# Re-timing of the expert-row units among the stages of the dense front, on ScalarE, VectorE and TensorE

A Trainium2 kernel in raw Bass, reviewed for correctness before it was run.

## The reference

~~~python
import math
import jax, jax.numpy as jnp
from jax import lax
import numpy as np
D_MODEL = 1024
BATCH = 1
SEQ = 1024
DEPTH = 1
MEM_LEN = 256
MLA_HEADS = 8
QK_NOPE_DIM = 64
QK_ROPE_DIM = 32
V_HEAD_DIM = 64
Q_LORA_RANK = 384
KV_LORA_RANK = 256
MLA_OUT = MLA_HEADS * V_HEAD_DIM
CONV_GROUPS = 8
CONV_DIM = 512
CONV_WIDTH = 3
GROUP_DIM = 64
MIX_WIDTH = MLA_OUT + CONV_DIM
IN_PROJ_COLS = Q_LORA_RANK + KV_LORA_RANK + QK_ROPE_DIM + 3 * CONV_DIM
ROPE_THETA = 10000.0
Q_BLOCK = 128
X_HEADS = 4
X_HEAD_DIM = D_MODEL // X_HEADS
PEER_HEADS = 8
PEER_KEYS = 128
PEER_EXPERTS = PEER_KEYS * PEER_KEYS
PEER_QDIM = 128
PEER_TOPK = 16
PEER_BLOCK = 128
EPS = 1e-6
kernel_name = 'hybrid_mla_shortconv_memxattn_peer'
def rmsnorm(t, g):
    tf = t.astype(jnp.float32)
    tf = tf * lax.rsqrt(jnp.mean(tf * tf, axis=-1, keepdims=True) + EPS)
    return (tf * g.astype(jnp.float32)).astype(t.dtype)
def rope_tables(positions, dim, dtype):
    inv = ROPE_THETA ** (-jnp.arange(0, dim, 2, dtype=jnp.float32) / dim)
    ang = positions.astype(jnp.float32)[..., None] * inv
    return jnp.cos(ang).astype(dtype), jnp.sin(ang).astype(dtype)
def apply_rope(t, cos, sin):
    half = t.shape[-1] // 2
    t1, t2 = t[..., :half], t[..., half:]
    return jnp.concatenate([t1 * cos - t2 * sin, t2 * cos + t1 * sin], axis=-1)
def mla_branch(c_q, c_kv, k_rope_raw, cos, sin, g_q, w_uq, g_kv, w_ukv):
    B, S, _ = c_q.shape
    q = (rmsnorm(c_q, g_q) @ w_uq).reshape(B, S, MLA_HEADS, QK_NOPE_DIM + QK_ROPE_DIM)
    q_nope = q[..., :QK_NOPE_DIM]
    q_rope = apply_rope(q[..., QK_NOPE_DIM:], cos[:, :, None, :], sin[:, :, None, :])
    kv = (rmsnorm(c_kv, g_kv) @ w_ukv).reshape(B, S, MLA_HEADS, QK_NOPE_DIM + V_HEAD_DIM)
    k_nope = kv[..., :QK_NOPE_DIM]
    v = kv[..., QK_NOPE_DIM:]
    k_rope = apply_rope(k_rope_raw, cos, sin)
    scale = 1.0 / math.sqrt(QK_NOPE_DIM + QK_ROPE_DIM)
    kpos = jnp.arange(S)
    def block(i):
        start = i * Q_BLOCK
        qn = lax.dynamic_slice_in_dim(q_nope, start, Q_BLOCK, axis=1)
        qr = lax.dynamic_slice_in_dim(q_rope, start, Q_BLOCK, axis=1)
        s = (jnp.einsum('bqhd,bkhd->bhqk', qn, k_nope)
             + jnp.einsum('bqhd,bkd->bhqk', qr, k_rope)).astype(jnp.float32) * scale
        qpos = start + jnp.arange(Q_BLOCK)
        mask = kpos[None, :] <= qpos[:, None]
        s = jnp.where(mask[None, None], s, -jnp.inf)
        p = jax.nn.softmax(s, axis=-1).astype(v.dtype)
        return jnp.einsum('bhqk,bkhd->bqhd', p, v)
    o = lax.map(block, jnp.arange(S // Q_BLOCK))
    return jnp.transpose(o, (1, 0, 2, 3, 4)).reshape(B, S, MLA_OUT)
def short_conv_branch(gate_b, gate_c, hx, conv_w):
    z = gate_c * hx
    zc = lax.conv_general_dilated(
        z, conv_w[:, None, :].astype(z.dtype), window_strides=(1,),
        padding=[(CONV_WIDTH - 1, 0)], dimension_numbers=('NWC', 'WIO', 'NWC'),
        feature_group_count=CONV_DIM)
    return gate_b * zc
def mixer_block(xn, cos, sin, w_in, g_q, w_uq, g_kv, w_ukv, conv_w, g_out, w_o):
    B, S, _ = xn.shape
    proj = xn @ w_in
    o1 = Q_LORA_RANK
    o2 = o1 + KV_LORA_RANK
    o3 = o2 + QK_ROPE_DIM
    o4 = o3 + CONV_DIM
    o5 = o4 + CONV_DIM
    y_mla = mla_branch(proj[..., :o1], proj[..., o1:o2], proj[..., o2:o3],
                       cos, sin, g_q, w_uq, g_kv, w_ukv)
    y_conv = short_conv_branch(proj[..., o3:o4], proj[..., o4:o5], proj[..., o5:], conv_w)
    y = jnp.concatenate([y_mla, y_conv], axis=-1).reshape(B, S, MIX_WIDTH // GROUP_DIM, GROUP_DIM)
    y = rmsnorm(y, g_out.reshape(MIX_WIDTH // GROUP_DIM, GROUP_DIM)).reshape(B, S, MIX_WIDTH)
    return y @ w_o
def memory_xattn(hn, memn, w_xq, w_xkv, w_xo):
    B, S, D = hn.shape
    M = memn.shape[1]
    q = (hn @ w_xq).reshape(B, S, X_HEADS, X_HEAD_DIM)
    kv = (memn @ w_xkv).reshape(B, M, 2, X_HEADS, X_HEAD_DIM)
    k, v = kv[:, :, 0], kv[:, :, 1]
    s = jnp.einsum('bshd,bmhd->bhsm', q, k).astype(jnp.float32) / math.sqrt(X_HEAD_DIM)
    p = jax.nn.softmax(s, axis=-1).astype(v.dtype)
    o = jnp.einsum('bhsm,bmhd->bshd', p, v).reshape(B, S, D)
    return o @ w_xo
def peer_ffn(hn, w_pq, sub_keys, u_experts, v_experts):
    B, S, D = hn.shape
    T = B * S
    xt = hn.reshape(T, D)
    q = (xt @ w_pq).reshape(T, PEER_HEADS, 2, PEER_QDIM // 2)
    s = jnp.einsum('thcd,hcnd->thcn', q, sub_keys).astype(jnp.float32)
    s_top, i_top = lax.top_k(s, PEER_TOPK)
    cand_s = (s_top[:, :, 0, :, None] + s_top[:, :, 1, None, :]).reshape(T, PEER_HEADS, PEER_TOPK * PEER_TOPK)
    cand_i = (i_top[:, :, 0, :, None] * PEER_KEYS + i_top[:, :, 1, None, :]).reshape(T, PEER_HEADS, PEER_TOPK * PEER_TOPK)
    best_s, best_pos = lax.top_k(cand_s, PEER_TOPK)
    experts = jnp.take_along_axis(cand_i, best_pos, axis=-1)
    gates = jax.nn.softmax(best_s, axis=-1).astype(hn.dtype)
    nb = T // PEER_BLOCK
    def block(args):
        xb, eb, gb = args
        u_sel = jnp.take(u_experts, eb, axis=0)
        a = jax.nn.gelu(jnp.einsum('td,thkd->thk', xb, u_sel)) * gb
        v_sel = jnp.take(v_experts, eb, axis=0)
        return jnp.einsum('thk,thkd->td', a, v_sel)
    out = lax.map(block, (xt.reshape(nb, PEER_BLOCK, D),
                          experts.reshape(nb, PEER_BLOCK, PEER_HEADS, PEER_TOPK),
                          gates.reshape(nb, PEER_BLOCK, PEER_HEADS, PEER_TOPK)))
    return out.reshape(B, S, D)
def setup_inputs(seed: int = 0) -> dict:
    key = jax.random.key(seed)
    ks = iter(jax.random.split(key, 32))
    f32 = jnp.float32
    def nrm(shape, scale):
        return jax.random.normal(next(ks), shape, f32) * scale
    def gain(shape):
        return 1.0 + 0.02 * jax.random.normal(next(ks), shape, f32)
    L = DEPTH
    x = jax.random.normal(next(ks), (BATCH, SEQ, D_MODEL), f32)
    mem = jax.random.normal(next(ks), (BATCH, MEM_LEN, D_MODEL), f32)
    offs = jax.random.randint(next(ks), (BATCH, 1), 0, 1024, dtype=jnp.int32)
    positions = offs + jnp.arange(SEQ, dtype=jnp.int32)[None, :]
    return {
        'x': x,
        'mem': mem,
        'positions': positions,
        'g_mix': gain((L, D_MODEL)),
        'w_in': nrm((L, D_MODEL, IN_PROJ_COLS), D_MODEL ** -0.5),
        'g_q': gain((L, Q_LORA_RANK)),
        'w_uq': nrm((L, Q_LORA_RANK, MLA_HEADS * (QK_NOPE_DIM + QK_ROPE_DIM)), Q_LORA_RANK ** -0.5),
        'g_kv': gain((L, KV_LORA_RANK)),
        'w_ukv': nrm((L, KV_LORA_RANK, MLA_HEADS * (QK_NOPE_DIM + V_HEAD_DIM)), KV_LORA_RANK ** -0.5),
        'conv_w': nrm((L, CONV_WIDTH, CONV_DIM), CONV_WIDTH ** -0.5),
        'g_out': gain((L, MIX_WIDTH)),
        'w_o': nrm((L, MIX_WIDTH, D_MODEL), MIX_WIDTH ** -0.5),
        'g_x': gain((L, D_MODEL)),
        'g_mem': gain((L, D_MODEL)),
        'w_xq': nrm((L, D_MODEL, D_MODEL), D_MODEL ** -0.5),
        'w_xkv': nrm((L, D_MODEL, 2 * D_MODEL), D_MODEL ** -0.5),
        'w_xo': nrm((L, D_MODEL, D_MODEL), D_MODEL ** -0.5),
        'g_ffn': gain((L, D_MODEL)),
        'w_pq': nrm((L, D_MODEL, PEER_HEADS * PEER_QDIM), D_MODEL ** -0.5),
        'sub_keys': nrm((L, PEER_HEADS, 2, PEER_KEYS, PEER_QDIM // 2), (PEER_QDIM // 2) ** -0.5),
        'u_experts': nrm((L, PEER_EXPERTS, D_MODEL), D_MODEL ** -0.5),
        'v_experts': nrm((L, PEER_EXPERTS, D_MODEL), PEER_HEADS ** -0.5),
        'g_final': gain((D_MODEL,)),
    }
def reference(x, mem, positions, g_mix, w_in, g_q, w_uq, g_kv, w_ukv, conv_w, g_out, w_o,
              g_x, g_mem, w_xq, w_xkv, w_xo, g_ffn, w_pq, sub_keys, u_experts, v_experts, g_final):
    cos, sin = rope_tables(positions, QK_ROPE_DIM, x.dtype)
    h = x
    for l in range(DEPTH):
        h = h + mixer_block(rmsnorm(h, g_mix[l]), cos, sin, w_in[l], g_q[l], w_uq[l],
                            g_kv[l], w_ukv[l], conv_w[l], g_out[l], w_o[l])
        h = h + memory_xattn(rmsnorm(h, g_x[l]), rmsnorm(mem, g_mem[l]),
                             w_xq[l], w_xkv[l], w_xo[l])
        h = h + peer_ffn(rmsnorm(h, g_ffn[l]), w_pq[l], sub_keys[l], u_experts[l], v_experts[l])
    return rmsnorm(h, g_final)
_drawn_inputs = setup_inputs
def setup_inputs(seed=0):
    import zlib
    import numpy as np
    out = dict(_drawn_inputs(seed))
    spreads = {}
    factors = {'g_q': 3.173, 'g_out': 2.716, 'g_x': 8.0, 'g_mem': 8.0, 'g_ffn': 22.886, 'g_final': 7.96}
    for name, (base, spread) in spreads.items():
        noise = np.random.default_rng([zlib.crc32(name.encode()), seed]).standard_normal(out[name].shape)
        drawn = base * np.exp(spread * noise) if base else spread * noise
        out[name] = __import__('jax').numpy.asarray(drawn.astype(out[name].dtype))
    for name, factor in factors.items():
        out[name] = (out[name] * factor).astype(out[name].dtype)
    return out
~~~

## The kernel before

This version passed the check below.

Parts that the change does not touch are left out, as marked.

~~~python
import math
from contextlib import ExitStack
import concourse.bass as bass
from concourse import mybir
F32 = mybir.dt.float32
BF16 = mybir.dt.bfloat16
U32 = mybir.dt.uint32
I32 = mybir.dt.int32
ALU = mybir.AluOpType
ACT = mybir.ActivationFunctionType
AX_X = mybir.AxisListType.X
P = 128
SEQ = 1024
D = 1024
KT = D // P
BLOCKS = SEQ // P
MEM = 256
HEADS = 8
NOPE, ROPE, VDIM = 64, 32, 64
HALF = ROPE // 2
QK = NOPE + ROPE
QRANK, KVRANK = 384, 256
QT, KVT = QRANK // P, KVRANK // P
LT = QT + KVT
CONV = 512
TAPS = 3
GROUPS, GDIM = 16, 64
XHEADS, XDIM = 4, 256
PHEADS, PKEYS, PDIM = 8, 128, 64
TOPK = 16
EXPERTS = PHEADS * TOPK
EPS = 1e-6
NEG = -1e30
LOWEST = -3e38
ROUNDER = 1.5 * 2 ** 23
TURN_PARTS = (6.28125, 0.0019350051879882812, 2 * math.pi - 6.28125 - 0.0019350051879882812)
PI_BELOW = 3.1415925
HALFC = 512
HB = 2
NG = BLOCKS // HB
GT = HB * P
HH = HB * HEADS
WRING = 4
HSLOTS = 3
WCHUNK = 2048
RING = 6
RECTS = [(0, 1, 16), (1, 1, 8), (2, 2, 5), (4, 4, 3), (8, 8, 1)]
CAND = sum(ni * nj for _, ni, nj in RECTS)
PAIRS = SEQ * TOPK * PHEADS // P // 2
BLOCK_PAIRS = EXPERTS // 2
RR = 8
OWN, ROWS_A_TURN = 3, 4
DIAGS = 4
HHALF = PHEADS // 2
LEAD = 16
PARTS = [(0, 0, 1), (0, 1, 1), (0, 2, 2), (0, 4, 4)] + [(b, hd, HHALF) for b in range(1, BLOCKS) for hd in (0, HHALF)]
PART_AT = {(b * EXPERTS + hd * TOPK) // 2: n for n, (b, hd, _) in enumerate(PARTS)}
PARTS_BEFORE = [sum(first < b for first, *_ in PARTS) for b in range(BLOCKS + 1)]
ROOM = {"x": 3, "xT": 1, "c": 3, "kr": 1, "gc": 3, "hx": 3, "gb": 3, "q": 1, "kv": 1, "qT": 1, "head": 1, "oT": 1,
        "wo": 3, "hT": 2, "xq": 2, "xs": 1, "pT": 2, "ox": 1, "cb": 2, "nT": 2, "pq": 3, "ps": 1}
FEWER = {"x": 3, "gc": 1, "hx": 1, "gb": 1, "wo": 1, "pT": 1, "nT": 2, "oT": 1, "ps": 1}
FIRST_UNITS = 13
ROOMS = [dict((stage, 0) for stage in ROOM)] + [dict((stage, n - (FEWER.get(stage, 0) if g == 1 else 0)) for stage, n in ROOM.items()) for g in range(1, NG)]
STAGES = [("x", 1), ("xT", 2 * HB), ("c", 3), ("kr", 1), ("gc", 2), ("hx", 2), ("gb", 2), ("q", 2 * HB), ("kv", 2 * HB),
          ("qT", 2 * HB), ("head", HH + 4), ("oT", HB), ("wo", 2 * HB), ("hT", 1), ("xq", 2 * HB), ("xs", 2 * HB), ("pT", 1),
          ("ox", 2 * HB), ("cb", 2 * HB),
          ("nT", 1), ("pq", 4), ("ps", 2 * HB)]
HALVED = ("head", "wo", "pT", "cb", "nT", "pq", "ps")
def halved_pairs():
    pairs, unit = set(), FIRST_UNITS
    for g in range(1, NG):
        for stage, jobs in STAGES:
            n = jobs * ROOMS[g][stage]
            if stage in HALVED:
                pairs.update(range(unit - 1, unit + n - 1))
            unit += n
    return pairs
HALVED_PAIRS = halved_pairs()
ROWS = SEQ * EXPERTS // P
OWNED = [n % ROWS_A_TURN < OWN and not (n // 2 in HALVED_PAIRS and n % 2) for n in range(ROWS)]
OWN_BEFORE = [sum(OWNED[:n]) for n in range(ROWS + 1)]
ADDED_BEFORE = [n - OWN_BEFORE[n] for n in range(ROWS + 1)]
POOL_CONSTS = 23
LATENTS = [(0, 2), (2, 1), (3, 2)]
G_MIX, G_Q, G_KV, G_OUT, G_X, G_MEM = 0, KT, KT + QT, KT + QT + KVT, 2 * KT + QT + KVT, 3 * KT + QT + KVT
G_COLS = 4 * KT + QT + KVT
# ... lines 87 to 100 left out
C_CQ, C_CKVR, C_CONV, C_UQ, C_UKV, C_HEAD, C_O, C_XQ, C_XK, C_XV, C_XO, C_PQ, C_KEYS = 0, 2, 4, 10, 12, 13, 16, 20, 24, 25, 26, 30, 32
CHUNKS = 35
HRING = 4
KEY_PARTS = 2
KEY_CHUNKS = 2 * KEY_PARTS
LATE_XW, LATE_WO, LATE_XQ = 4, 20, 22
LATE_STEPS = [4] * LATE_XW + [1] * (LATE_WO - LATE_XW)
LATE_ENDS = [sum(LATE_STEPS[:f + 1]) for f in range(LATE_WO)]
LATE_AT_TURN = [1, 1, 1, 1, 2, 1, 2, 1, 2, 1, 2, 1] + [2, 2, 2, 1, 1, 1, 1, 0]
# ... lines 110 to 113 left out
def bank_jobs():
# ... lines 115 to 119 left out
    for g in range(NG):
# ... lines 121 to 126 left out
        add("c", 3, "A")
        add("kr", 1, "A")
        add("gc", 2, "A")
        add("ss", 1, "A")
        add("hx", 2, "D")
        add("gb", 2, "D")
        for b in range(HB + 1):
            if b < HB:
# ... lines 135 to 137 left out
            if b:
                some("qT", (2 * b - 2, 2 * b - 1), "A")
                some("kT", (2 * b - 2, 2 * b - 1), "A")
        add("oT", HB, "D")
        if g == 0:
            for stage, at, who in (("wo", (0, 2), "D"), ("hT", (0, 1), "D"), ("xqb", (0, 1), "A"), ("xs", (0, 2), "A"), ("pT", (0, 1), "A"),
                                   ("oxb", (0, 1), "A"), ("cb", (0, 2), "D"), ("hT", (2, 3), "D"), ("nT", (0, 1), "A"),
                                   ("pqb", (0,), "A"), ("ps", (0, 1), "A"), ("xqb", (3,), "A"), ("xs", (1, 3), "A"),
                                   ("pT", (2, 3), "A"), ("oxb", (2, 3), "A"), ("cb", (1, 3), "D"), ("nT", (2, 3), "A"),
                                   ("pqb", (1,), "A"), ("ps", (4, 5), "A"), ("pq", (2, 3), "A"), ("ps", (2, 3, 6, 7), "A")):
                some(stage, at, who)
            continue
        add("wo", 2 * HB, "D")
        add("hT", 2 * HB, "D")
        add("xq", 2 * HB, "A")
        add("xs", 2 * HB, "A")
        add("pT", 2 * HB, "A")
        add("ox", 2 * HB, "A")
        add("cb", 2 * HB, "D")
        add("nT", 2 * HB, "A")
        for j in range(2):
            some("pq", (2 * j, 2 * j + 1), "A")
            some("ps", [4 * b + 2 * j + c for b in range(HB) for c in range(2)], "A")
    return jobs
JOBS = bank_jobs()
JOB = {(part, stage, i): n for n, (part, stage, i, _) in enumerate(JOBS)}
EMPTIER = [who for *_, who in JOBS]
COUNT = [EMPTIER[:n + 1].count(who) for n, who in enumerate(EMPTIER)]
# ... lines 166 to 187 left out
CHUNK_LAST = chunk_last_jobs()
# ... lines 189 to 195 left out
CHUNK_IN = chunk_arrivals()
# ... lines 197 to 206 left out
TURNS = turn_counts()
KB = 1024
FIRST_BYTE = 16512
LAST_BYTE = 229344
def layer_kernel(nc, w, out):
    ctx = ExitStack()
    with ctx:
# ... lines 214 to 217 left out
        def sem(name):
            return ctx.enter_context(nc.semaphore(name))
        def dram(name, shape):
            return nc.dram_tensor(name, shape, F32, kind="Internal").ap()
# ... lines 222 to 296 left out
        T = own("T", [P, KT, GT])
# ... lines 298 to 335 left out
        ps = ctx.enter_context(nc.psum_tensor("ps", [P, 8, HALFC], F32))
# ... lines 337 to 572 left out
        def _(pool):
# ... lines 574 to 597 left out
            for n in range(BLOCKS * EXPERTS):
# ... lines 599 to 611 left out
                else:
                    pool.wait_ge(ax_set, ADDED_BEFORE[m + 1])
                pool.indirect_dma_start(out=rows[n % RR][:], out_offset=None, in_=w["experts"][:, :],
                                        in_offset=bass.IndirectOffsetOnAxis(ap=idx[:, b % 2, k:k + 1], axis=0))\
                    .then_inc(rows_in[n % RR], 16)
        @block.scalar
        def _(act):
# ... lines 619 to 651 left out
                                           scale=gate[:, b % 2, k:k + 1]).then_inc(av_set, 1)
                            if OWNED[n]:
                                m = OWN_BEFORE[n]
                                if m >= DIAGS:
                                    act.wait_ge(mm_set, m - DIAGS + 1)
                                act.drain()
                                act.activation(diag[:, m % DIAGS, :], ident[:], ACT.Copy,
                                               scale=weight[:, p % 4, r:r + 1]).then_inc(diag_set, 1)
                    if p + 1 in PART_AT:
                        exp_gates(PART_AT[p + 1])
                    yield
            def memory_keys():
                for part in range(KEY_PARTS):
                    filled(act, "m", "kv", 2 * part)
                    act.copy(xkT[:, 4 * part:4 * part + 2, :], bank("m", "kv", 2 * part).rearrange("p (k m) -> p k m", k=2))\
                        .then_inc(act_out, 1)
            def late_out(f):
                act.wait_ge(late_set, f + 1)
                if f < LATE_XW:
                    act.copy(xv[:, f % 2, half_cols(f // 2)], late_bank(f)).then_inc(late_act, 1)
                elif f < LATE_WO:
                    act.copy(late_xw(f), late_bank(f)).then_inc(late_act, 1)
                else:
                    act.copy(T2[:, 0:4, tokens(1)], late_bank(f).rearrange("p (m t) -> p m t", m=4)).then_inc(late_act, 1)
            def enter(g):
                act.wait_ge(x_in, 16 * (g + 1))
                for b in range(HB):
                    act.drain()
                    act.activation((junk if g else first_junk)[:], (xs if g else h)[:, b, :], ACT.Square, accum_out=ss[:, b:b + 1])
                act.drain()
                root(std[:, 0:HB], ss[:, 0:HB], D).then_inc(root_set, 1)
            def front(g, work):
                if g > 1:
                    enter(g)
                if g:
                    take(work, ROOMS[g]["x"])
                    take(work, 2 * HB * ROOMS[g]["xT"])
                for i, (first, n) in enumerate(LATENTS):
                    take(work, ROOMS[g]["c"])
                    filled(act, g, "c", i)
                    two = bank(g, "c", i)[:, 0:n * GT].rearrange("p (m t) -> p m t", m=n)
                    act.activation(sq[:, first:first + n, :], two, ACT.Square).then_inc(sq_set, 1)
                    for m in range(n):
                        ins = act.activation(lat[:, first + m, :], two[:, m, :], ACT.Copy,
                                             scale=gcol[:, G_Q + first + m:G_Q + first + m + 1])
                    ins.then_inc(act_out, 1)
                take(work, ROOMS[g]["kr"])
                filled(act, g, "kr", 0)
                act.copy(krs[:].rearrange("p b r -> p (b r)"), bank(g, "kr", 0)[:, 0:HB * ROPE]).then_inc(act_out, 1)
                for i in range(2):
                    take(work, ROOMS[g]["gc"])
                    filled(act, g, "gc", i)
                    act.copy(gcb[:, 2 * i:2 * i + 2, :].rearrange("p m t -> p (m t)"), bank(g, "gc", i)).then_inc(act_out, 1)
                filled(act, g, "ss", 0)
                both = bank(g, "ss", 0)
                root(std[:, 4:4 + HB], both[:, 0:HB], QRANK, QK, 1)
                root(std[:, 4 + HB:4 + 2 * HB], both[:, HB:2 * HB], KVRANK).then_inc(act_out, 1)
                take(work, 2 * ROOMS[g]["hx"])
                for i in range(2):
                    take(work, ROOMS[g]["gb"])
                    emptied(act, g, "gb", i)
                    act.activation(gsq[:, 2 * i:2 * i + 2, :], T2[:, 4 + 2 * i:6 + 2 * i, :], ACT.Square).then_inc(gsq_set, 1)
                act.wait_ge(latr_set, g + 1)
# ... lines 715 to 751 left out
                def turned(i, part):
                    n, first = key_blocks(g, i) * P, part * HALFC
                    if first >= n:
                        return
                    j, m = g * HH + i, min(n - first, HALFC)
                    act.wait_ge(turn_set, TURNS[j] + part + 1)
                    if i >= 2 and part == 0:
                        act.wait_ge(weigh_set, j - 1)
                    act.copy(probT[:, i % 2, first:first + m], ps[:, 4, 0:m]).then_inc(pt_set, 1)
                def heads_out(half):
                    act.wait_ge(weigh_set, g * HH + 8 * half + 8)
                    act.wait_ge(yc_set, (g + 1) * 4)
                    src = ps[:, 5, :].rearrange("p (q b d) -> p b q d", q=4, b=HB)
                    cols = slice(4 * VDIM * half, 4 * VDIM * (half + 1))
                    act.copy(ot[:, :, cols].rearrange("p b (q d) -> p b q d", q=4), src)
# ... lines 767 to 786 left out
                if g == 0:
                    late_out(LATE_WO - 4)
                    late_out(LATE_WO - 2)
                take(work, HB * ROOMS[g]["oT"])
                def squares(stage, b, col):
                    if (g, stage, b) == (0, "wo", 1):
                        act.wait_ge(late_dve, LATE_WO // 2 + 2)
                    else:
# ... lines 795 to 818 left out
                def scores_out(b, j):
                    for c in range(2):
                        i = 4 * b + 2 * j + c
                        filled(act, g, "ps", i)
                        first = (c * PHEADS + j * 4) * PKEYS
                        act.copy(choice[:, b, first:first + HALFC], bank(g, "ps", i)).then_inc(act_out, 1)
                def block_squares(stage, b, col, dst, times, bias):
                    squares(stage, b, col)
# ... lines 827 to 831 left out
                if g == 0:
                    block_squares("wo", 0, 4, 12, XDIM, 2)
                    for j in range(2):
                        block_out("xqb", 0, j)
                    for n, i in enumerate((0, 2)):
                        cross_exps(i, n)
                    for i in range(2):
                        turned_out("pT", i, T)
                    for j in range(2):
                        block_out("oxb", 0, j)
                    block_squares("wo", 1, 4, 12, XDIM, 2)
                    block_squares("cb", 0, 8, 16, 1.0, 0)
                    for i in range(2):
                        turned_out("nT", i, T)
                    block_queries_out(0)
                    scores_out(0, 0)
                    late_out(LATE_XQ)
                    keep_h(0)
                    block_out("xqb", 1, 1)
                    for n, i in enumerate((1, 3)):
                        cross_exps(i, 2 + n)
                    exp_gates(0)
                    for i in range(2, 4):
                        turned_out("pT", i, T)
                    for j in range(2):
                        block_out("oxb", 1, j)
                    take(work, 6)
                    block_squares("cb", 1, 8, 16, 1.0, 0)
                    take(work, 1)
                    for i in range(2, 4):
                        turned_out("nT", i, T)
                    take(work, 2)
                    block_queries_out(1)
                    act.wait_ge(xv_stored, 16)
                    scores_out(1, 0)
                    enter(1)
                    for i in range(2, 4):
                        take(work, 2)
                        features_out("pq", i)
                    for b in range(HB):
                        scores_out(b, 1)
                    return
                for i in range(2 * HB):
                    take(work, ROOMS[g]["wo"])
                    if i >= HB:
                        squares("wo", i - HB, 4)
                act.drain()
                root(std[:, 12:12 + HB], ss[:, 4:4 + HB], D, XDIM, 2).then_inc(root_set, 1)
                take(work, ROOMS[g]["hT"])
                for i in range(2 * HB):
                    take(work, ROOMS[g]["xq"])
                    features_out("xq", i)
                for i in range(2 * HB):
                    take(work, ROOMS[g]["xs"])
                    cross_exps(i, i)
                take(work, ROOMS[g]["pT"])
                for i in range(2 * HB):
                    turned_out("pT", i, T)
                for i in range(2 * HB):
                    take(work, ROOMS[g]["ox"])
# ... lines 892 to 897 left out
                root(std[:, 16:16 + HB], ss[:, 8:8 + HB], D).then_inc(root_set, 1)
                take(work, ROOMS[g]["nT"])
                for i in range(2 * HB):
                    turned_out("nT", i, T)
                for j in range(2):
                    for i in (2 * j, 2 * j + 1):
# ... lines 904 to 907 left out
                    for b in range(HB):
                        take(work, ROOMS[g]["ps"])
                        scores_out(b, j)
            act.wait_ge(dve_set, 1)
# ... lines 912 to 917 left out
            root(std[:, 20:22], ss[:, 12:14], D).then_inc(root_set, 1)
            enter(0)
            act.wait_ge(angle_set, 1)
            act.activation(sin_t[:], ang[:, 2], ACT.Sin)
# ... lines 922 to 929 left out
        def _(pe):
            def open_bank(part, stage, i):
                n = JOB[part, stage, i]
                if n >= RING:
                    pe.wait_ge(act_out if EMPTIER[n - RING] == "A" else dve_out, COUNT[n - RING])
                return ps[:, n % RING, :]
            def turn(part, stage, i, src, tiles=4, rows=P):
                dst = open_bank(part, stage, i)
# ... lines 938 to 940 left out
            def row_work():
                for p in range(PAIRS + 1):
                    for n in (2 * p - 2, 2 * p - 1):
# ... lines 944 to 952 left out
                        for half in range(2):
                            mm = pe.matmul(ps[:, 6 + half, :], diag[:, m % DIAGS, :], rows[n % RR][:, D + half * HALFC:D + (half + 1) * HALFC],
                                           start=(k == 0), stop=(k == EXPERTS - 2))
                        mm.then_inc(mm_set, 1)
                    yield
            def spaced(work, units, steps):
                at_step = [(u + 1) * steps // units - 1 for u in range(units)]
                def step(n):
                    take(work, at_step.count(n))
# ... lines 962 to 1057 left out
            def front(g, work):
# ... lines 1059 to 1237 left out
                def cross_values(i):
                    chunk_in(pe, chunk_no(g, C_XV))
                    values = chunk(chunk_no(g, C_XV))
                    emptied(pe, g, "pT", 2 * HB - 1)
                    dst = open_bank(g, "ox", i)
                    for m in range(2):
# ... lines 1244 to 1248 left out
                def block_cross_values(b, j):
                    emptied(pe, g, "pT", 2 * b + 1)
                    dst = open_bank(g, "oxb", 2 * b + j)
                    for m in range(4):
# ... lines 1253 to 1255 left out
                    mm.then_inc(bank_set, 1)
                def cross_out(i, units):
                    half, b = i // HB, i % HB
                    if g:
                        emptied(pe, g, "ox", 2 * HB - 1)
                    else:
                        emptied(pe, g, "oxb", 2 * b + 1)
                    project(g, "cb", i, C_XO + 2 * half, T2, b, spaced(work, units, 8))
                def turn_normed(i):
                    bb = g * HB + i // 2
                    pe.wait_ge(hn_set, bb + 1)
                    turn(g, "nT", i, lambda k: hn[:, bb % 3, (4 * (i % 2) + k) * P:(4 * (i % 2) + k + 1) * P])
                def queries(i, units):
                    features(g, "pq", i, [(C_PQ + 3 * (i // 2), (2 * i + m) % 4 * P, HALFC) for m in range(2)],
                             spaced(work, units, 16))
                def block_queries(b, step=None):
                    emptied(pe, g, "nT", 2 * b + 1)
                    dst = open_bank(g, "pqb", b)
                    for m in range(4):
# ... lines 1275 to 1284 left out
                def scores(b, j):
                    keys = chunk(chunk_no(g, C_KEYS))
                    chunk_in(pe, chunk_no(g, C_KEYS))
                    i = 4 * b + 2 * j
                    banks = [open_bank(g, "ps", i + c) for c in range(2)]
                    if g == 0 and j == 0:
                        emptied(pe, g, "pqb", b)
# ... lines 1292 to 1323 left out
                        turn_normed(i)
                    block_queries(0)
                    scores(0, 0)
                    rest_of(late)
                    block_cross_queries(1, 1)
                    for i in (1, 3):
                        cross_scores(i)
                    for i in range(2, 4):
                        turn_cross(i)
                    for j in range(2):
                        block_cross_values(1, j)
                    take(work, 2)
                    for i in (1, 3):
                        cross_out(i, 2)
                    take(work, 1)
                    for i in range(2, 4):
                        turn_normed(i)
                    block_queries(1, spaced(work, 2, 32))
                    scores(1, 0)
                    for i in range(2, 4):
                        queries(i, 2)
                    for b in range(HB):
                        scores(b, 1)
                    return
                take(work, ROOMS[g]["hT"])
                for i in range(2 * HB):
                    turn_stream(i)
                emptied(pe, g, "hT", 2 * HB - 1)
                for i in range(2 * HB):
                    cross_queries(i)
                for i in range(2 * HB):
                    take(work, ROOMS[g]["xs"])
                    cross_scores(i)
                take(work, ROOMS[g]["pT"])
                for i in range(2 * HB):
                    turn_cross(i)
                for i in range(2 * HB):
                    take(work, ROOMS[g]["ox"])
                    cross_values(i)
                for i in range(2 * HB):
                    cross_out(i, ROOMS[g]["cb"])
                take(work, ROOMS[g]["nT"])
                for i in range(2 * HB):
                    turn_normed(i)
                emptied(pe, g, "nT", 2 * HB - 1)
                for j in range(2):
                    for i in (2 * j, 2 * j + 1):
                        queries(i, ROOMS[g]["pq"])
                    for b in range(HB):
                        take(work, ROOMS[g]["ps"])
                        scores(b, j)
            pe.wait_ge(pool_set, POOL_CONSTS)
# ... lines 1376 to 1387 left out
        def _(dve):
            def topk(part):
                b, first_hd, heads = PARTS[part]
                emptied(dve, b // HB, "ps", b % HB * 4 + 2 * (first_hd // HHALF) + 1)
                psc = scores_s[:, b % HB]
                steps_t, picks_t = steps[b % HB][:, first_hd:first_hd + heads], picks[b % HB][:, first_hd:first_hd + heads]
# ... lines 1394 to 1521 left out
            def piece(upto):
                if parts_done[0] < upto and next(chosen, None) == "part":
                    parts_done[0] += 1
            def row_work():
# ... lines 1526 to 1551 left out
            def scale_x(g):
# ... lines 1553 to 1555 left out
                for b in range(HB):
                    dve.tensor_scalar(xs[:, b, :], (xs if g else h)[:, b, :], rinv[:, b:b + 1], None, ALU.mult).then_inc(scaled_set, 1)
            def turned_x(g, i):
                b, q = i // 2, i % 2
# ... lines 1560 to 1564 left out
                    if part == 1:
                        for i in range(2 * HB):
                            turned_x(0, i)
                    filled(dve, "m", "kv", 2 * part + 1)
                    dve.tensor_copy(xkT[:, 4 * part + 2:4 * part + 4, :], bank("m", "kv", 2 * part + 1).rearrange("p (k m) -> p k m", k=2))\
                        .then_inc(dve_out, 1)
            def late_out(f):
                dve.wait_ge(late_set, f + 1)
                if f < LATE_XW:
                    dve.tensor_copy(xv[:, f % 2, half_cols(f // 2)], late_bank(f)).then_inc(late_dve, 1)
                elif f < LATE_WO:
                    dve.tensor_copy(late_xw(f), late_bank(f)).then_inc(late_dve, 1)
                else:
                    dve.tensor_tensor(h[:, 1, half_cols(f - LATE_WO)], h[:, 1, half_cols(f - LATE_WO)], late_bank(f), ALU.add)\
                        .then_inc(late_dve, 1)
            def add_to_h(g, stage, i):
                half, b = i // HB, i % HB
                filled(dve, g, stage, i)
                if g and stage == "wo" and i == 0:
                    dve.wait_ge(stream_in, 16 * g)
                dve.tensor_tensor(h[:, b, half_cols(half)], h[:, b, half_cols(half)], bank(g, stage, i), ALU.add)\
                    .then_inc(dve_out, 1)
            def front(g, work):
                if g:
                    first = min(1, ROOMS[g]["x"])
                    take(work, first)
                    if g > 1:
                        scale_x(g)
                    take(work, ROOMS[g]["x"] - first)
                    for i in range(2 * HB):
                        take(work, ROOMS[g]["xT"])
                        turned_x(g, i)
                take(work, 3 * ROOMS[g]["c"])
                take(work, ROOMS[g]["kr"])
                take(work, 2 * ROOMS[g]["gc"])
                emptied(dve, g, "ss", 0)
                dve.reciprocal(rinv[:, 4:4 + 2 * HB], std[:, 4:4 + 2 * HB]).then_inc(latr_set, 1)
                dve.tensor_copy(z[:, :, 0:2], zt[:])
                for i in range(2):
                    take(work, ROOMS[g]["hx"])
                    filled(dve, g, "hx", i)
                    emptied(dve, g, "gc", i)
                    dve.tensor_tensor(z[:, 2 * i:2 * i + 2, 2:], gcb[:, 2 * i:2 * i + 2, :],
                                      bank(g, "hx", i).rearrange("p (m t) -> p m t", m=2), ALU.mult).then_inc(dve_out, 1)
                dve.drain()
                if g == 0:
                    dve.wait_ge(taps_in, 16 * 3)
                for m in range(4):
                    dve.tensor_scalar(T2[:, 4 + m, :], z[:, m, 0:GT], convw[:, 0, m:m + 1], None, ALU.mult)
                dve.drain()
                for k in (1, 2):
# ... lines 1616 to 1621 left out
                for i in range(2):
                    take(work, ROOMS[g]["gb"])
                    filled(dve, g, "gb", i)
                    dve.tensor_tensor(T2[:, 4 + 2 * i:6 + 2 * i, :], T2[:, 4 + 2 * i:6 + 2 * i, :],
                                      bank(g, "gb", i).rearrange("p (m t) -> p m t", m=2), ALU.mult).then_inc(dve_out, 1)
                def turned_pairs(b):
                    tile = qk[b % 2]
                    emptied(dve, g, "kr", 0)
                    dve.tensor_copy(tile[:, HEADS:, NOPE:], krs[:, b, :].unsqueeze(1).to_broadcast([P, HEADS, ROPE]))
                    emptied(dve, g, "kv", 2 * b + 1)
# ... lines 1632 to 1680 left out
                if g == 0:
                    late_out(LATE_WO - 5)
                first = min(1, HB * ROOMS[g]["oT"])
                take(work, first)
                dve.wait_ge(root_set, roots(g, 2))
# ... lines 1686 to 1691 left out
                if g == 0:
                    late_out(LATE_WO - 3)
                take(work, HB * ROOMS[g]["oT"] - first)
                for b in range(HB):
                    filled(dve, g, "oT", b)
                    dve.tensor_tensor(T2[:, 0:4, tokens(b)], bank(g, "oT", b).rearrange("p (k t) -> p k t", k=4),
                                      gains(G_OUT, 4), ALU.mult).then_inc(dve_out, 1)
                if g == 0:
                    late_out(LATE_WO - 1)
                def turned_h(i):
                    b, q = i // 2, i % 2
                    filled(dve, g, "hT", i)
                    if i == 0 and g + 1 < NG:
                        dve.wait_ge(vals_stored, 16 * (g + 1))
                    dve.tensor_tensor(T[:, 4 * q:4 * q + 4, tokens(b)], bank(g, "hT", i).rearrange("p (k t) -> p k t", k=4),
                                      gains(G_X + 4 * q, 4), ALU.mult).then_inc(dve_out, 1)
                def spread(b):
# ... lines 1709 to 1714 left out
                def cross_biggest(i):
# ... lines 1716 to 1720 left out
                    dve.tensor_scalar(xbias[:, b, 2 * half:2 * half + 2], xmx[:, b, 2 * half:2 * half + 2],
                                      rinv[:, 12 + b:13 + b], None, ALU.mult).then_inc(xmax_set, 1)
                def inverse(first, n, root_no):
                    dve.wait_ge(root_set, roots(g, root_no))
# ... lines 1725 to 1730 left out
                if g == 0:
                    for i in (0, 2):
                        add_to_h(g, "wo", i)
                    for i in range(2):
                        turned_h(i)
# ... lines 1736 to 1747 left out
                    while parts_done[0] < 1:
                        piece(1)
                    inverse(13, 1, 4)
                    for i in (1, 3):
                        cross_biggest(i)
                    for _ in range(2):
                        piece(2)
                    spread(1)
                    for _ in range(2):
                        piece(2)
                    for i in (1, 3):
                        for _ in range(3):
                            take(work)
                            piece(2)
                        add_to_h(g, "cb", i)
                    inverse(17, 1, 6)
                    normed(1)
                    take(work, 4)
                    scale_x(1)
                    take(work, 3)
                    return
                for i in range(2 * HB):
                    take(work, ROOMS[g]["wo"])
                    add_to_h(g, "wo", i)
                take(work, ROOMS[g]["hT"])
                for i in range(2 * HB):
                    turned_h(i)
                inverse(12, HB, 3)
                take(work, 2 * HB * ROOMS[g]["xq"])
                for i in range(2 * HB):
                    take(work, ROOMS[g]["xs"])
                    cross_biggest(i)
                    if i > HB:
                        spread(i - HB - 1)
                first = min(1, ROOMS[g]["pT"] - 1)
                take(work, first)
                spread(HB - 1)
                take(work, ROOMS[g]["pT"] - first)
                take(work, 2 * HB * ROOMS[g]["ox"])
                for i in range(2 * HB):
                    take(work, ROOMS[g]["cb"])
                    add_to_h(g, "cb", i)
                first = min(1, ROOMS[g]["nT"])
                take(work, first)
                inverse(16, HB, 4)
                for b in range(HB):
                    normed(b)
                take(work, ROOMS[g]["nT"] - first)
                take(work, 4 * ROOMS[g]["pq"])
                take(work, 2 * HB * ROOMS[g]["ps"])
            dve.memset(eps[:, 0:1], EPS)
            dve.memset(eps[:, 1:2], QK * EPS)
# ... lines 1800 to 1809 left out
            dve.drain()
            dve.tensor_scalar(a[1], a[1], ROUNDER, None, ALU.subtract)
            dve.drain()
            for part in TURN_PARTS:
                dve.scalar_tensor_tensor(out=a[0], in0=a[1], scalar=-part, in1=a[0], op0=ALU.mult, op1=ALU.add)
                dve.drain()
            dve.tensor_scalar(a[2], a[0], PI_BELOW, -PI_BELOW, ALU.min, ALU.max)
            dve.drain()
            dve.scalar_tensor_tensor(out=a[3], in0=a[2], scalar=-1.0, in1=a[2], op0=ALU.mult, op1=ALU.max)
# ... lines 1819 to 1823 left out
            for m in range(2):
                dve.tensor_scalar(mems[:, m, :], memx[:, m, :], rinv[:, 20 + m:21 + m], None, ALU.mult).then_inc(scaled_set, 1)
            for i in range(4):
                m, q = i // 2, i % 2
# ... lines 1828 to 1840 left out
def kernel(**inputs):
# ... lines 1842 to 1847 left out
    at = np.cumsum([0, QRANK, KVRANK + ROPE, CONV, CONV, CONV])
    gate_b, gate_c, hx = (w_in[:, at[i]:at[i + 1]] for i in (2, 3, 4))
    arrays = {
        "x": one["x"], "mem": one["mem"],
        "pos": one["positions"].reshape(BLOCKS, P).T,
        "inv_freq": (np.float32(10000.0) ** (-np.arange(0, ROPE, 2, dtype=np.float32) / np.float32(ROPE)))[None],
        "gcol": np.concatenate([one[k].reshape(-1, P).T for k in ("g_mix", "g_q", "g_kv", "g_out", "g_x", "g_mem")], 1),
        "g_ffn": one["g_ffn"][None], "g_final": g["g_final"][None],
        "conv_w": one["conv_w"].reshape(1, TAPS * CONV),
        "w_cq": _chunks(w_in[:, at[0]:at[1]], 1, QRANK),
        "w_ckvr": _chunks(w_in[:, at[1]:at[2]], 1, KVRANK + ROPE),
        "w_conv": np.concatenate([_chunks(m, 1, CONV) for m in (gate_c, hx, gate_b)]),
        "w_uq": one["w_uq"].reshape(QT, P, 2, QRANK).transpose(2, 1, 0, 3).reshape(2, P, QT * QRANK),
        "w_ukv": one["w_ukv"].reshape(KVT, P, D).transpose(1, 0, 2).reshape(1, P, KVT * D),
# ... lines 1862 to 1871 left out
    w = {k: nc.dram_tensor("in_" + k, a.shape, mybir.dt.from_np(a.dtype), kind="ExternalInput").ap() for k, a in arrays.items()}
    for name in ("cross_a", "cross_b"):
        w[name] = nc.dram_tensor(name, [4, P, WCHUNK], F32, kind="Internal").ap()
    out = nc.dram_tensor("out", [1, SEQ, D], F32, kind="ExternalOutput").ap()
# ... lines 1876 to 1878 left out
~~~

## The change

The expert-row work is cut into units that each engine slips between the stages of the next group's dense layers. This version moves units to where engines would otherwise idle. Group 1 gives up its `kr` unit and one `hT` unit for two units at `nT`. Later groups run a unit inside the entry norm and one after the `hT` transposes, and group 0 empties its `nT` banks before a row unit instead of after.

~~~diff
--- before.py
+++ after.py
@@ -57,9 +57,9 @@
 PART_AT = {(b * EXPERTS + hd * TOPK) // 2: n for n, (b, hd, _) in enumerate(PARTS)}
 PARTS_BEFORE = [sum(first < b for first, *_ in PARTS) for b in range(BLOCKS + 1)]
 ROOM = {"x": 3, "xT": 1, "c": 3, "kr": 1, "gc": 3, "hx": 3, "gb": 3, "q": 1, "kv": 1, "qT": 1, "head": 1, "oT": 1,
         "wo": 3, "hT": 2, "xq": 2, "xs": 1, "pT": 2, "ox": 1, "cb": 2, "nT": 2, "pq": 3, "ps": 1}
-FEWER = {"x": 3, "gc": 1, "hx": 1, "gb": 1, "wo": 1, "pT": 1, "nT": 2, "oT": 1, "ps": 1}
+FEWER = {"x": 3, "gc": 1, "hx": 1, "gb": 1, "wo": 1, "kr": 1, "hT": 1, "pT": 1, "oT": 1, "ps": 1}
 FIRST_UNITS = 13
 ROOMS = [dict((stage, 0) for stage in ROOM)] + [dict((stage, n - (FEWER.get(stage, 0) if g == 1 else 0)) for stage, n in ROOM.items()) for g in range(1, NG)]
 STAGES = [("x", 1), ("xT", 2 * HB), ("c", 3), ("kr", 1), ("gc", 2), ("hx", 2), ("gb", 2), ("q", 2 * HB), ("kv", 2 * HB),
           ("qT", 2 * HB), ("head", HH + 4), ("oT", HB), ("wo", 2 * HB), ("hT", 1), ("xq", 2 * HB), ("xs", 2 * HB), ("pT", 1),
@@ -672,20 +672,22 @@
                 elif f < LATE_WO:
                     act.copy(late_xw(f), late_bank(f)).then_inc(late_act, 1)
                 else:
                     act.copy(T2[:, 0:4, tokens(1)], late_bank(f).rearrange("p (m t) -> p m t", m=4)).then_inc(late_act, 1)
-            def enter(g):
+            def enter(g, work=None, units=0):
                 act.wait_ge(x_in, 16 * (g + 1))
                 for b in range(HB):
                     act.drain()
                     act.activation((junk if g else first_junk)[:], (xs if g else h)[:, b, :], ACT.Square, accum_out=ss[:, b:b + 1])
+                take(work, units)
                 act.drain()
                 root(std[:, 0:HB], ss[:, 0:HB], D).then_inc(root_set, 1)
             def front(g, work):
+                first = min(1, ROOMS[g]["x"])
                 if g > 1:
-                    enter(g)
+                    enter(g, work, first)
                 if g:
-                    take(work, ROOMS[g]["x"])
+                    take(work, ROOMS[g]["x"] - (first if g > 1 else 0))
                     take(work, 2 * HB * ROOMS[g]["xT"])
                 for i, (first, n) in enumerate(LATENTS):
                     take(work, ROOMS[g]["c"])
                     filled(act, g, "c", i)
@@ -856,12 +858,11 @@
                     for j in range(2):
                         block_out("oxb", 1, j)
                     take(work, 6)
                     block_squares("cb", 1, 8, 16, 1.0, 0)
-                    take(work, 1)
                     for i in range(2, 4):
                         turned_out("nT", i, T)
-                    take(work, 2)
+                    take(work, 3)
                     block_queries_out(1)
                     act.wait_ge(xv_stored, 16)
                     scores_out(1, 0)
                     enter(1)
@@ -1344,11 +1345,12 @@
                         queries(i, 2)
                     for b in range(HB):
                         scores(b, 1)
                     return
-                take(work, ROOMS[g]["hT"])
+                take(work, ROOMS[g]["hT"] - 1)
                 for i in range(2 * HB):
                     turn_stream(i)
+                take(work, 1)
                 emptied(pe, g, "hT", 2 * HB - 1)
                 for i in range(2 * HB):
                     cross_queries(i)
                 for i in range(2 * HB):
@@ -1585,9 +1587,9 @@
                 dve.tensor_tensor(h[:, b, half_cols(half)], h[:, b, half_cols(half)], bank(g, stage, i), ALU.add)\
                     .then_inc(dve_out, 1)
             def front(g, work):
                 if g:
-                    first = min(1, ROOMS[g]["x"])
+                    first = min(2, ROOMS[g]["x"])
                     take(work, first)
                     if g > 1:
                         scale_x(g)
                     take(work, ROOMS[g]["x"] - first)
@@ -1768,11 +1770,12 @@
                     return
                 for i in range(2 * HB):
                     take(work, ROOMS[g]["wo"])
                     add_to_h(g, "wo", i)
-                take(work, ROOMS[g]["hT"])
+                take(work, ROOMS[g]["hT"] - 1)
                 for i in range(2 * HB):
                     turned_h(i)
+                take(work, 1)
                 inverse(12, HB, 3)
                 take(work, 2 * HB * ROOMS[g]["xq"])
                 for i in range(2 * HB):
                     take(work, ROOMS[g]["xs"])
~~~

## The check

The check is the build for the chip, then a run in the instruction-level simulator with its race detector on. The run must end, and the outputs must be finite and agree with the reference within bounds. The ways it can end:

A. it passes
B. a data race: two accesses to the same memory (SBUF, PSUM or DRAM) that nothing orders, a PSUM bank conflict among them
C. a semaphore race: a wait that different increments can meet, or an increment or clear that is not ordered with a wait and can change what the wait sees
D. deadlock or hang: instructions wait on each other for ever, whether the build finds the cycle, the simulator stops, or the run times out
E. NaN or inf turns up in an output or on the way
F. wrong values: finite, but they differ from the reference by more than the check allows
G. a read of memory that was never written or still holds another tile's data, or an access out of bounds
H. the build refuses the kernel: no space, an operand or instruction that the hardware rules do not allow, or a check of the builder such as low-precision accumulation
I. the chip stops the program with an error

## The review, before the run

**Unit totals.** The old `FEWER` removed 3+2+2+2+4+1+2+2+4 = 22 units from group 1. The new one removes 3+2+2+2+4+1+1+1+2+4 = 22. Group 1 keeps 105 of 127 units, so the fronts still end at units 118, 245 and 372.
- Group 0 totals 13 on each engine. ScalarE runs 6+3+4, VectorE 6+4+3, and TensorE 2+4+1+2+4.
- `pq` of group 1 still starts at unit 106. Block 2's first scores therefore still come out after unit 111, ahead of the part due at pair 128.

**Ownership.** `HALVED_PAIRS` shifts.
- Only even pairs matter. Pair 92 becomes 90, and 96 is new, so one more row of block 1 is added instead of multiplied.
- `OWN_BEFORE` and `ADDED_BEFORE` are recomputed from `OWNED`.
- k = 0 and k = 126 are even with n % 4 of 0 and 2, so they stay owned. `start=(k == 0), stop=(k == EXPERTS - 2)` still opens and closes banks 6 and 7.
- Pair 64 was halved before and still is, so block 1's first added row is unchanged.

**Unit dependencies.** TensorE iteration p multiplies pair p-1. ScalarE iteration p needs the dots of pair p. Through `act.wait_ge(mm_set, m - DIAGS + 1)` it needs at most TensorE iteration p-1. By the layout of `halved_pairs`, VectorE iteration p adds at most a row of pair p-1, so it needs at most ScalarE p-1. Each moved unit is tested against these.

**`enter` for g > 1, base U.**
- ScalarE runs iteration U before the root. That needs dots U, which VectorE computes before `scale_x`, and TensorE U-1, from the previous front.
- VectorE now runs U and U+1 before `scale_x`. U+1 needs at most ScalarE U, which precedes the root. The root needs nothing later, so no cycle forms.
- ScalarE takes 1+2 = 3 units.
- `ss` is still followed by `act.drain()` before `root` reads it. A row unit after an undrained `Square` already occurs between `squares("wo", ...)` calls.
- `enter(0)` and `enter(1)` call `take(None, 0)`, harmless if `take` loops over a count. Its body is not shown.
- `first` is rebound by the `LATENTS` loop only after its last use.

**Group 0 tail.**
- ScalarE now empties `nT` 2 and 3 after iteration 5. TensorE's iteration 6 multiplies pair 5 and needs only ScalarE 5. Its `turn_normed` needs `normed(1)`, which follows the root of `block_squares`.
- VectorE iteration 8 waits for ScalarE 7, which comes after those empties.
- ScalarE 8 uses diagonals 12 and 13. The second waits for owned row 9, in pair 6, done in TensorE iteration 7 inside `block_queries(1, ...)`. That call waits for `nT` 3, emptied earlier.
- `exp_gates(1)` at iteration 7 needs only VectorE's top-k.

**`hT`.**
- Group 1 takes 0 and then 1; later groups take 1 and then 1. Group 0 returns earlier, so no count of -1 is reached.
- TensorE's transposes need ring slots of `oT` and `wo` jobs, already emptied. VectorE empties all four before its late unit, and `emptied(pe, g, "hT", 2 * HB - 1)` still guards the reads of `T`.
- ScalarE's second unit needs dots that VectorE computes after `turned_h`, which needs nothing from that unit.

**`nT` and `kr` in group 1.**
- `nT` takes units 104 and 105, in the same order as later groups. `normed` writes `hn` slots 2 and 0; block 0's slot was last used for dots at pair 63.
- `kr` with zero units is what group 0 already runs. `spaced` over zero units builds an empty list.

**Gate parts.** Pairs 32, 64 and 96 fall at iterations 31, 63 and 95, still within `hx`, `head` and `ox`. Waiting there for top-k adds little to the existing wait for the same iteration's dots.

**Rest.** Tiles, shapes, PSUM banks and DMAs are unchanged. The Trainium skill's PSUM page says a starting matmul clears flags only in its own bank, so row units cannot disturb ring banks 0 to 5. One row moving to the VectorE sum changes rounding only.

**Least trust.** The unit inside `enter` deserves the least, since it now stands between the group's loads and the root that VectorE waits for, and parts of the row loops are hidden. A hang there would need a dependency beyond those above, and none is visible.

Chances: A 92%, B 2%, C 0.5%, D 4%, E 0.2%, F 0.6%, G 0.3%, H 0.3%, I 0.1%.

Forecast: A

## The result

The version passed the check. It also gave the right result on a Trainium2 chip.

## An earlier try

An earlier version of this change deadlocked:

~~~text
DeadlockException: Deadlock detected!
simulate(): machine quiescent with 18 timeline(s) still parked — deadlock:
  core 0 I-14719: parked on DeviceAcquire { device: Engine { engine: PE, component: WAIT_STAGE }, role: OTHER, parts: DeviceParts { mask: 65535, mode: 0 } }
  core 0 I-14719: parked on SemWait { wait: SyncWait { sync_type: semaphore, id: 185, ant_name: Some("diag_set"), wait_mode: sem_ge_imm, wait_value: Some(147), wait_reg: None }, receive_overhead_ns: 29 }
  core 0 I-14720: parked on DeviceAcquire { device: Engine { engine: PE, component: WAIT_STAGE }, role: OTHER, parts: DeviceParts { mask: 65535, mode: 0 } }
  core 0 I-14723: parked on DeviceAcquire { device: Engine { engine: PE, component: WAIT_STAGE }, role: OTHER, parts: DeviceParts { mask: 65535, mode: 0 } }
  core 0 I-1574: parked on SemWait { wait: SyncWait { sync_type: semaphore, id: 184, ant_name: Some("ax_set"), wait_mode: sem_ge_imm, wait_value: Some(78), wait_reg: None }, receive_overhead_ns: 8 }
  core 0 I-20378: parked on SemWait { wait: SyncWait { sync_type: semaphore, id: 135, ant_name: Some("act_out"), wait_mode: sem_ge_imm, wait_value: Some(107), wait_reg: None }, receive_overhead_ns: 7 }
[cut]
~~~

From that version to this one:

~~~diff
--- before.py
+++ after.py
@@ -52,19 +52,19 @@
 OWN, ROWS_A_TURN = 3, 4
 DIAGS = 4
 HHALF = PHEADS // 2
 LEAD = 16
 PARTS = [(0, 0, 1), (0, 1, 1), (0, 2, 2), (0, 4, 4)] + [(b, hd, HHALF) for b in range(1, BLOCKS) for hd in (0, HHALF)]
 PART_AT = {(b * EXPERTS + hd * TOPK) // 2: n for n, (b, hd, _) in enumerate(PARTS)}
 PARTS_BEFORE = [sum(first < b for first, *_ in PARTS) for b in range(BLOCKS + 1)]
 ROOM = {"x": 3, "xT": 1, "c": 3, "kr": 1, "gc": 3, "hx": 3, "gb": 3, "q": 1, "kv": 1, "qT": 1, "head": 1, "oT": 1,
         "wo": 3, "hT": 2, "xq": 2, "xs": 1, "pT": 2, "ox": 1, "cb": 2, "nT": 2, "pq": 3, "ps": 1}
-FEWER = {"x": 3, "gc": 1, "hx": 1, "gb": 1, "wo": 1, "pT": 1, "oT": 1, "ps": 1}
+FEWER = {"x": 3, "gc": 1, "hx": 1, "gb": 1, "wo": 1, "kr": 1, "hT": 1, "pT": 1, "oT": 1, "ps": 1}
 FIRST_UNITS = 13
 ROOMS = [dict((stage, 0) for stage in ROOM)] + [dict((stage, n - (FEWER.get(stage, 0) if g == 1 else 0)) for stage, n in ROOM.items()) for g in range(1, NG)]
 STAGES = [("x", 1), ("xT", 2 * HB), ("c", 3), ("kr", 1), ("gc", 2), ("hx", 2), ("gb", 2), ("q", 2 * HB), ("kv", 2 * HB),
           ("qT", 2 * HB), ("head", HH + 4), ("oT", HB), ("wo", 2 * HB), ("hT", 1), ("xq", 2 * HB), ("xs", 2 * HB), ("pT", 1),
           ("ox", 2 * HB), ("cb", 2 * HB),
           ("nT", 1), ("pq", 4), ("ps", 2 * HB)]
 HALVED = ("head", "wo", "pT", "cb", "nT", "pq", "ps")
 def halved_pairs():
     pairs, unit = set(), FIRST_UNITS
~~~

## Which parts matter

Each of these was run through the same check:

- the change without its part at lines 61 to 61 (from `FEWER = {"x": 3, "gc": 1, "hx": 1, "gb": 1, "wo": 1, "pT": 1, "nT": 2,`) of the kernel before: passed the check
- the change without its part at lines 681 to 687 (from `act.drain()`) of the kernel before: passed the check

## Why

**The unit count before group 1's queries is what decides.** A unit is one trip of each engine's `row_work`. The earlier try differs only in the `FEWER` line: it lacks `"kr": 1, "hT": 1`, so it removes 20 units from group 1 where this version removes 22. It deadlocked.

Counting from `FIRST_UNITS = 13`, with three units per `pq` job:

- Earlier try: `pq` 0 holds units 108 to 110 and `pq` 1 holds 111 to 113.
- This version: 106 to 108 and 109 to 111.

**What stopped in the earlier try.** Its halved even pairs up to 110 number 22, so `OWN_BEFORE[224]` is 168 - 22 = 146 and `ADDED_BEFORE[224]` is 78.

- TensorE's wait for `diag_set` at 147 is therefore for row 224, in pair 112. TensorE reaches it in unit 113, inside `queries(1, ...)` and before `scores(0, 0)`.
- The wait for `ax_set` at 78 is `pool.wait_ge(ax_set, ADDED_BEFORE[m + 1])` for row 223, the added row of pair 111. VectorE adds that pair in unit 112.

So VectorE never finished unit 112. Block 2's first part begins at pair 128; if `LEAD = 16` is subtracted, its deadline is 112.

In VectorE's order, the top-k of that part would stand before the dots of pair 112. It starts with `emptied(dve, b // HB, "ps", ...)`, which for this part asks for `ps` 1 of group 1. In ScalarE's order, `scores_out(0, 0)` empties that bank after unit 113, hence after unit 112, which needs VectorE's dots. By that order VectorE waits for ScalarE's later `scores_out`, and ScalarE's unit 112 waits for VectorE's later dots. TensorE's `scores(0, 0)` is held behind row 224 as well.

In this version the scores come out after unit 111, so the part can be chosen when unit 112 begins. By this count no unit is spare: one more before `scores_out(0, 0)` should close the same cycle (not run).

**The place of a unit matters less.** The run with the old `FEWER` passed. It also removes 22 units and starts `pq` at 106; only the units among `kr`, `hT` and `nT` differ.

**The unit inside `enter`.** ScalarE's unit U needs VectorE's dots of U, which come before `scale_x`. VectorE's U+1 needs at most ScalarE's U, which comes before `root(...).then_inc(root_set, 1)`. The root needs no unit after U. The run without this part passed too, so neither order of the unit and the root closes a cycle. A slip that made VectorE take, before `scale_x`, a unit whose ScalarE partner stands after something `scale_x` feeds could close one (not run).

**`hT`.** TensorE and VectorE take `ROOMS[g]["hT"] - 1` and then 1, while ScalarE takes the whole room at once. Group 1 has 1 and later groups 2, so the totals agree. Removing two `hT` units from group 1 would give -1 (0 if `take` loops over a count) and then 1 against ScalarE's 0, and the engines would drift apart by a unit (not run).

**Group 0 tail.** ScalarE takes 6, 3 and 4 units, TensorE 2, 4, 1, 2 and 4, VectorE 6, 4 and 3: 13 each. TensorE's unit 6 needs ScalarE's unit 5, which still precedes the moved `turned_out("nT", i, T)`.

**Row sums.** `OWNED` is derived from the same rooms by `halved_pairs`. Halved pair 92 becomes 90 and 96 is new. Rows k = 0 and k = 126 stay owned, so `start=(k == 0), stop=(k == EXPERTS - 2)` still opens and closes each block.

**Not settled.** The use of `LEAD` and the `pq` loop of ScalarE are in lines left out. The engine behind `act_out` at 107 is not named, and the count cannot be rebuilt from the printed jobs. Unit 112 fits both printed counts and 128 - 16. No run without the group 0 or `hT` parts is shown.

## On a chip

The result states that this version gave the right output on a Trainium2 chip, so the ordering held there for the timing it met. A simulator run meets one set of instruction timings, beside what its race detector looks for; whether the new placement is faster on the chip rests on nothing shown.

## The review in hindsight

The forecast of A was right, and the deciding step was the first one: "The old `FEWER` removed 3+2+2+2+4+1+2+2+4 = 22 units from group 1. The new one removes 3+2+2+2+4+1+1+1+2+4 = 22." The earlier try, two units off that total, deadlocked.

The review left the margin unstated. The review wrote that the scores "come out after unit 111, ahead of the part due at pair 128". That suggests 16 units to spare. `LEAD = 16` is printed beside `PARTS` and `PART_AT`, and if that lead is subtracted, 128 - 16 = 112 leaves no spare unit. The line that uses `LEAD` is left out, so the review could not prove this, but the constant was there to be tried.

Its doubt lay elsewhere. "The unit inside `enter` deserves the least" trust, it said, yet the run without that part passed, and so does the version with it. The place to watch was the sum of units ahead of `pq`, which the review had counted correctly but not set against that deadline.

## What to carry to other kernels

When filler work is moved among the stages of several engines, count the units ahead of each result that the filler itself needs later, and compare that number with the deadline less any lead. Two units too many before group 1's scores stopped the earlier try, while versions that start `pq` at unit 106 with a different placement passed. Check also that every engine takes the same number of units in total, wherever a count is split into parts.
